# A change to a kernel

A Trainium2 kernel in Tile. Each change is traced through the code before it is run; then its result is given, and at the end why.

## The inputs

From the reference program:

~~~python
D_MODEL = 1024
BATCH = 1
SEQ = 1024
DEPTH = 1
D_RNN = 1024
RNN_HEADS = 16
RNN_HEAD_DIM = D_RNN // RNN_HEADS
CONV_WIDTH = 4
RG_C = 8.0
D_SGU = 1024
SGU_GROUPS = 8
SGU_GROUP_DIM = D_SGU // SGU_GROUPS
CHUNK = 128
IN_COLS = 2 * D_RNN + 2 * D_SGU + 2 * D_MODEL
SPLIT_POINTS = (D_RNN, 2 * D_RNN, 2 * D_RNN + D_SGU, 2 * D_RNN + 2 * D_SGU, 2 * D_RNN + 2 * D_SGU + D_MODEL)
D_FF = -(-8 * D_MODEL // (3 * 256)) * 256
EPS = 1e-6
kernel_name = "hybrid_rglru_chunked_sgu_gated_block"
_first_inputs = setup_inputs
_narrow_inputs = setup_inputs
~~~

The reference program's inputs, by name, type and shape:

~~~text
x: float32 [1, 1024, 1024]
norm_mix_g: float32 [1, 1024]
w_in: float32 [1, 1024, 6144]
conv_w: float32 [1, 4, 1024]
conv_b: float32 [1, 1024]
rg_wa: float32 [1, 16, 64, 64]
rg_ba: float32 [1, 16, 64]
rg_wx: float32 [1, 16, 64, 64]
rg_bx: float32 [1, 16, 64]
rg_lambda: float32 [1, 1024]
sgu_ln_g: float32 [1, 1024]
sgu_ln_b: float32 [1, 1024]
sgu_ws: float32 [1, 8, 128, 128]
sgu_bs: float32 [1, 8, 128]
w_proj_a: float32 [1, 1024, 1024]
w_proj_b: float32 [1, 1024, 1024]
w_out: float32 [1, 1024, 1024]
norm_ffn_g: float32 [1, 1024]
w_gate_up: float32 [1, 1024, 5632]
w_down: float32 [1, 2816, 1024]
norm_final_g: float32 [1024]
~~~

## The kernel

This version passes the check below.

~~~python
from contextlib import ExitStack
import concourse.bass as bass
import concourse.tile as tile
from concourse import mybir
from concourse.masks import make_identity
from concourse._compat import with_exitstack
F32 = mybir.dt.float32
F32R = mybir.dt.float32r
I32 = mybir.dt.int32
AF = mybir.ActivationFunctionType
ALU = mybir.AluOpType
P = 128
T = 1024
D = 1024
NT = T // P
NK = D // P
HALF = 512
CONV = 4
GROUPS = 8
DFF = 2816
NF = DFF // P
CHUNKS = [(0, 2)] + [(k, 4) for k in range(2, NF, 4)]
NCH = len(CHUNKS)
EPS = 1e-6
RG_C = 8.0
PV = {}
_o = 0
for _name, _n in (("conv_w", 32), ("conv_b", 8), ("ba", 8), ("bx", 8), ("ln_b", 8)):
    PV[_name] = (_o, _o + _n)
    _o += _n
NPV = _o
RNN_X, RNN_GATE, SGU_U, SGU_V, GATE_A, GATE_B = 0, 8, 16, 24, 32, 40
def hs(h):
    return slice(h * HALF, (h + 1) * HALF)
def ts(t):
    return slice(t * P, (t + 1) * P)
@with_exitstack
def block_kernel(ctx: ExitStack, tc: tile.TileContext, a: dict, out: bass.AP):
    nc = tc.nc
    act, dve, pool, pe = nc.scalar, nc.vector, nc.gpsimd, nc.tensor
    const = ctx.enter_context(tc.tile_pool(name="const", bufs=1))
    slots = ctx.enter_context(tc.tile_pool(name="slots", bufs=7))
    wpool = ctx.enter_context(tc.tile_pool(name="wpool", bufs=2))
    psum = ctx.enter_context(tc.tile_pool(name="psum", bufs=8, space=bass.MemoryType.PSUM))
    dram = ctx.enter_context(tc.tile_pool(name="dram", bufs=1, space=bass.MemoryType.DRAM))
    small = ctx.enter_context(tc.tile_pool(name="small", bufs=4))
    def blocks(name):
        return [[dram.tile([P, 4, HALF], F32, name=f"{name}{h}{kh}") for kh in range(2)] for h in range(2)]
    ya_d, yb_d, mb_d = blocks("ya_d"), blocks("yb_d"), blocks("mb_d")
    sga_d = [dram.tile([P, T], F32, name=f"sga_d{f}") for f in range(NK)]
    sgb_d = [dram.tile([P, T], F32, name=f"sgb_d{f}") for f in range(NK)]
    mix_d = [dram.tile([P, GROUPS // 2, T], F32, name=f"mix_d{q}") for q in range(2)]
    ff_d = [dram.tile([P, nk, T], F32, name=f"ff_d{c}") for c, (_, nk) in enumerate(CHUNKS)]
    def ps(name):
        return psum.tile([P, HALF], F32, name=name, tag="ps")
    def slot(name, shape=(P, 4, 2, HALF), dt=F32R):
        return slots.tile(list(shape), dt, name=name, tag="s")
    def split(hi, lo, src, eng=None):
        act.activation(hi, src, AF.Copy)
        (eng or dve).tensor_sub(lo, src, hi.bitcast(F32))
    def mm3(o, lh, ll, rh, rl, start, stop, **kw):
        pe.matmul(o, lh, rh, start=start, stop=False, **kw)
        pe.matmul(o, lh, rl, start=False, stop=False, **kw)
        pe.matmul(o, ll, rh, start=False, stop=stop, **kw)
    clock = [0]
    due = {}
    def later(n, fn):
        due.setdefault(clock[0] + n, []).append(fn)
    def tick():
        clock[0] += 1
        for fn in due.pop(clock[0], []):
            fn()
    loads, queue, where, left, ready = [], [], {}, [], {}
    state = {"load": 0, "next": 0, "limit": 0, "ahead": 5}
    def enqueue(ld, key, make):
        where[key] = len(queue)
        left[ld] += 1
        queue.append((ld, key, make))
    def new_load(src, nk=4):
        loads.append([src, nk, None])
        left.append(0)
        return len(loads) - 1
    def start_loads(upto=None):
        while state["load"] < (upto or len(loads)) and (state["load"] < 2 or left[state["load"] - 2] == 0):
            ld = loads[state["load"]]
            ld[2] = wpool.tile([P, 4, HALF], F32, name=f"wraw{state['load']}", tag="wraw")
            nc.sync.dma_start(ld[2][:, :ld[1]], ld[0])
            state["load"] += 1
    def pump(upto):
        while state["next"] < min(upto, len(queue)):
            start_loads()
            ld, key, make = queue[state["next"]]
            ready[key] = make(loads[ld][2])
            left[ld] -= 1
            state["next"] += 1
        start_loads()
    def weight(key):
        i = where[key]
        pump(i + 1)
        pump(min(i + 1 + state["ahead"], state["limit"]))
        return ready[key]
    def allow(n):
        state["limit"] = n
        pump(min(n, state["next"] + 1))
    def split_w(src, name, eng=None):
        hl = wpool.tile([P, 2, HALF], F32R, name=name, tag="whl", bufs=8)
        split(hl[:, 0], hl[:, 1], src, eng)
        return hl
    by_pool = [("wv0", 5), ("wv0", 7)]
    def plan_tm(name, src, nk, raws):
        for j in range(raws):
            ld = new_load(src[j], nk)
            for k in range(nk):
                key = (name, j * nk + k)
                enqueue(ld, key, lambda raw, k=k, key=key: split_w(raw[:, k], f"{key[0]}_{key[1]}",
                                                               pool if key in by_pool else None))
    LEFT = {"M1": "A11", "M2": "A12", "M3": "S4", "M4": "A22", "M5": "S1", "M6": "S2", "M7": "S3"}
    STEADY = ("M1", "M5", "M6", "M2", "M7", "M3", "M4")
    LATE = ("M1", "M2", "M5", "M6", "M3", "M7", "M4")
    NORMED = ("M1", "M2", "M6", "M5", "M7", "M3", "M4")
    cur, postponed = {"misc": None}, []
    def plan(names, srcs, order=STEADY):
        lds = [new_load(s) for s in srcs]
        for m in order:
            for name, ld in zip(names, lds):
                def make(raw, name=name, m=m):
                    dve = pool if name in () else nc.vector
                    b11, b21, b12, b22 = (raw[:, i] for i in range(4))
                    if m == "M1":
                        return split_w(b11, f"{name}_b11")
                    if m == "M2":
                        return split_w(b21, f"{name}_b21")
                    if m in ("M5", "M6") and (name, "t1") not in ready:
                        ready[(name, "t1")] = True
                        dve.tensor_sub(b11, b12, b11)
                        dve.tensor_sub(b12, b22, b12)
                    if m == "M6":
                        ready[(name, "b22")] = split_w(b22, f"{name}_b22")
                        dve.tensor_sub(b22, b22, b11)
                        return split_w(b22, f"{name}_t2")
                    if m == "M7":
                        return split_w(b12, f"{name}_t3")
                    if m == "M5":
                        return split_w(b11, f"{name}_t1")
                    if m == "M4":
                        dve.tensor_sub(b21, b21, b22)
                        return split_w(b21, f"{name}_t4")
                    return ready[(name, "b22")]
                enqueue(ld, (name, m), make)
    def wino(name, ops, c11, c21, c12, c22, c11_dst=None, order=STEADY):
        t = {}
        def u(n):
            t[n] = cur["misc"].tile([P, HALF], F32, name=f"{name}_{n}", tag="u", bufs=6)
            return t[n]
        def post(m):
            if m == "M1":
                act.activation(u("y1"), t["p1"], AF.Copy)
            elif m == "M2":
                d = t["y1"] if c11_dst is None else c11_dst
                dve.tensor_add(d, t["y1"], t["p3"])
                c11(d)
            elif m == "M5":
                act.activation(u("m5"), t["p2"], AF.Copy)
            elif m == "M6":
                act.activation(u("u2"), t["p1"], AF.Copy)
            elif m == "M7":
                dve.tensor_add(t["m5"], t["m5"], t["p1"])
                c22(t["m5"])
            elif m == "M3":
                dve.tensor_add(t["u2"], t["u2"], t["p2"])
                c12(t["u2"])
            else:
                c21(t["p1"])
        for m in order:
            w = weight((name, m))
            x = ops[LEFT[m]]
            p = {"M2": "p3", "M5": "p2", "M3": "p2"}.get(m, "p1")
            start, stop = m in ("M1", "M5", "M2"), m in ("M4", "M3", "M2")
            if start:
                t[p] = ps(f"{name}_{p}")
            for k in range(4):
                mm3(t[p], w[:, 0, ts(k)], w[:, 1, ts(k)], x[:, k, 0], x[:, k, 1], start and k == 0,
                    stop and k == 3, skip_group_check=True)
            if cur["misc"] is None:
                postponed.append(lambda m=m: post(m))
            else:
                post(m)
            yield
    def run(*gens, hooks=()):
        gens, i = list(gens), 0
        while gens:
            for g in list(gens):
                try:
                    next(g)
                except StopIteration:
                    gens.remove(g)
                    continue
                tick()
                if i < len(hooks) and hooks[i] is not None:
                    hooks[i]()
                i += 1
    def operands(st, name):
        ops = {}
        (a11, a12), (a21, a22) = st
        def put(key, src, ks):
            if key not in ops:
                ops[key] = slot(f"{name}_{key}")
            for k in ks:
                split(ops[key][:, k, 0], ops[key][:, k, 1], src[:, k])
        def each(eng, fn, o, x, y):
            for k in range(4):
                getattr(eng, fn)(o[:, k], x[:, k], y[:, k])
        lo, hi = (0, 1), (2, 3)
        res = [lambda: (put("A11", a11, lo + hi), each(pool, "tensor_sub", a11, a11, a21)),
               lambda: (put("A22", a22, lo + hi), each(pool, "tensor_add", a21, a21, a22)),
               None,
               lambda: put("A12", a12, lo),
               lambda: put("A12", a12, hi),
               lambda: put("S1", a21, lo),
               lambda: (put("S1", a21, hi), each(dve, "tensor_sub", a22, a22, a11)),
               lambda: (put("S2", a22, lo), each(pool, "tensor_sub", a12, a12, a22)),
               lambda: put("S2", a22, hi),
               lambda: put("S3", a11, lo),
               lambda: put("S3", a11, hi),
               None,
               lambda: put("S4", a12, lo),
               lambda: put("S4", a12, hi)]
        return ops, res
    for hf in range(2):
        plan_tm(f"wv{hf}", a["w_v"][2 * hf:2 * hf + 2], 4, 2)
    plan(["u0", "u1"], [a["w_u"][0], a["w_u"][1]], LATE)
    IN = ["r0", "u2", "r1", "u3", "r2", "g0", "r3", "g1", "r4", "g2", "r5", "g3", "r6", "g4", "r7", "g5", "g6", "g7"]
    for n in IN:
        plan([n], [a[f"w_{n[0]}"][int(n[1])]])
    for n in "ba":
        plan([f"p{n}0", f"p{n}1"], [a[f"w_p{n}"][0], a[f"w_p{n}"][1]])
        for q in (2, 3):
            plan([f"p{n}{q}"], [a[f"w_p{n}"][q]])
    for hf in range(2):
        plan_tm(f"wo{hf}", a["w_out"][2 * hf:2 * hf + 2], 4, 2)
    plan(["f0", "f1"], [a["w_gu"][0], a["w_gu"][1]], NORMED)
    for f in range(2, NF):
        plan([f"f{f}"], [a["w_gu"][f]])
    for c, (k, nk) in enumerate(CHUNKS):
        for hf in range(2):
            plan_tm(f"wd{c}{hf}", [a["w_down"][hf][:, k:k + nk]], nk, 1)
    pv = const.tile([P, NPV], F32, name="pv")
    eps_t = const.tile([P, 1], F32, name="eps_t")
    ident = const.tile([P, P], F32, name="ident")
    dve.memset(eps_t, EPS)
    make_identity(nc, ident)
    act.activation(small.tile([P, 1], F32, name="warm"), eps_t, AF.Gelu_apprx_tanh)
    def par(name, f):
        o = PV[name][0] + f
        return pv[:, o:o + 1]
    def rstd_of(var, scale, name):
        s = small.tile([P, 4], F32, name=name, tag="rstd")
        dve.tensor_scalar(s[:, 0:1], var, scale, EPS, ALU.mult, ALU.add)
        act.activation(s[:, 1:2], var, AF.Sqrt, scale=scale, bias=eps_t)
        dve.reciprocal(s[:, 1:2], s[:, 1:2])
        dve.scalar_tensor_tensor(s[:, 2:3], s[:, 0:1], s[:, 1:2], s[:, 1:2], ALU.mult, ALU.mult)
        dve.tensor_scalar(s[:, 2:3], s[:, 2:3], -0.5, 1.5, ALU.mult, ALU.add)
        dve.tensor_mul(s[:, 3:4], s[:, 2:3], s[:, 1:2])
        return s[:, 3:4]
    def rstd_early(var, scale, name):
        s = small.tile([P, 3], F32, name=name, tag="rstd")
        h, y, t = (s[:, i:i + 1] for i in range(3))
        dve.tensor_scalar(h, var, -0.5 * scale, -0.5 * EPS, ALU.mult, ALU.add)
        dve.tensor_scalar(y.bitcast(I32), h.bitcast(I32), -0.5, float(0x5F3759DF - 2 ** 22 - 2 ** 30),
                          ALU.mult, ALU.add)
        for _ in range(3):
            dve.scalar_tensor_tensor(t, y, y, h, ALU.mult, ALU.mult)
            dve.scalar_tensor_tensor(y, t, 1.5, y, ALU.add, ALU.mult)
        return y
    def transposed(src, name):
        res = []
        for q in range(2):
            tp = ps(f"{name}_t{q}")
            for j in range(4):
                pe.transpose(tp[:, ts(j)], src[q][:, ts(j)], ident)
            res.append(tp.rearrange("p (j t) -> p j t", j=4))
        return res
    def tm_half(acc, name, A, t, ks, free=0, inner={}):
        for k in ks:
            w = weight((name, k))
            x = A[t // 4][k // 4][:, k % 4, :, ts(t % 4)]
            mm3(acc, x[:, 0], x[:, 1], w[:, 0], w[:, 1], k == 0, k == NK - 1)
            if k < free:
                allow(state["limit"] + 1)
            if k in inner:
                inner[k]()
    state["limit"] = NK
    H = [[slot(f"h{h}{kh}") for kh in range(2)] for h in range(2)]
    tmp = slot("tmp", (P, 4, D), F32)
    with tc.tile_pool(name="phv", bufs=1) as wk:
        g_mix = tmp[:, 3]
        ws = wk.tile([P, GROUPS, 2, P], F32R, name="ws")
        shift = wk.tile([P, GROUPS, P], F32, name="shift")
        ones = wk.tile([P, P], F32R, name="ones", tag="vb", bufs=2)
        wraw = wk.tile([P, GROUPS, P], F32, name="ws_raw", tag="vn", bufs=2)
        bs_bc = wk.tile([P, GROUPS, P], F32, name="bs_bc", tag="vn", bufs=2)
        v0 = {}
        def x_load(t):
            for c in ((slice(0, HALF), slice(HALF, D)) if t == 0 else (slice(0, D),)):
                nc.sync.dma_start(tmp[:, t % 3, c], a["x"][ts(t), c])
        def x_norm(t):
            xt = tmp[:, t % 3]
            ssq = small.tile([P, 2], F32, name=f"rx{t}_ssq", tag="ssq")
            junk = ps(f"sq{t}")
            for i in range(2):
                act.activation(junk, xt[:, hs(i)], AF.Square, accum_out=ssq[:, i:i + 1])
            dve.tensor_add(ssq[:, 0:1], ssq[:, 0:1], ssq[:, 1:2])
            r = rstd_early(ssq[:, 0:1], 1.0 / D, f"rx{t}")
            for c in ((hs(0), hs(1)) if t == 0 else (slice(0, D),)):
                dve.scalar_tensor_tensor(xt[:, c], xt[:, c], r, g_mix[:, c], ALU.mult, ALU.mult)
        def x_fm(t):
            xt = tmp[:, t % 3]
            for kh, tp in enumerate(transposed((xt[:, hs(0)], xt[:, hs(1)]), f"hx{t}")):
                d = H[t // 4][kh][:, :, :, ts(t % 4)]
                split(d[:, :, 0], d[:, :, 1], tp)
                tps[kh] = tp
        ops = {n: slot(f"h_{n}") for n in ("S1", "S2")}
        tps = [None, None]
        def x_sums(t):
            c = ts(t % 4)
            st = wk.tile([P, 2, HALF], F32, name=f"xs{t}", tag="vn", bufs=2)
            s1, s2 = (st[:, i].rearrange("p (k t) -> p k t", k=4) for i in range(2))
            act.activation(s1, tps[0], AF.Copy)
            dve.tensor_add(s1, s1, tps[1])
            a11 = H[0][0][:, :, :, c].bitcast(F32)
            pool.tensor_sub(s2, s1, a11[:, :, 0])
            pool.tensor_sub(s2, s2, a11[:, :, 1])
            split(ops["S1"][:, :, 0, c], ops["S1"][:, :, 1, c], s1, pool)
            later(1, lambda: split(ops["S2"][:, :, 0, c], ops["S2"][:, :, 1, c], s2, pool))
        def gelu_v0(t, acc):
            v0[t] = wk.tile([P, HALF], F32, name=f"va{t}", tag="va", bufs=8)
            act.activation(v0[t], acc, AF.Gelu_apprx_tanh)
        def ws_split():
            pool.affine_select(wraw, wraw, pattern=[[0, GROUPS], [1, P]], compare_op=ALU.is_ge, fill=0.0,
                               base=0, channel_multiplier=-1)
            act.activation(ones, ident, AF.Copy, scale=0.0, bias=1.0)
            split(ws[:, :, 0], ws[:, :, 1], wraw, pool)
        def ws_sums():
            for q in range(2):
                rs = ps(f"rs{q}")
                pe.matmul(rs, ones, ws[:, 4 * q:4 * q + 4, 0], start=True, stop=False)
                pe.matmul(rs, ones, ws[:, 4 * q:4 * q + 4, 1], start=False, stop=True)
                for j in range(4):
                    g = 4 * q + j
                    dve.scalar_tensor_tensor(shift[:, g], rs[:, ts(j)], par("ln_b", g), bs_bc[:, g],
                                             ALU.mult, ALU.add)
        x_load(0)
        nc.sync.dma_start(g_mix, a["norm_mix_g"].to_broadcast([P, D]))
        start_loads(1)
        x_load(1)
        start_loads()
        x_load(2)
        nc.sync.dma_start(pv, a["pv"])
        nc.sync.dma_start(wraw, a["ws"])
        nc.sync.dma_start(bs_bc, a["sgu_bs"].rearrange("a (g t) -> a g t", g=GROUPS).to_broadcast([P, GROUPS, P]))
        x_norm(0)
        x_fm(0)
        x_load(3)
        x_norm(1)
        prev = None
        for t in range(NT):
            if 0 < t < NT - 2:
                x_norm(t + 2)
            acc = ps(f"pv0{t}")
            tm_half(acc, "wv0", H, t, range(NK), free=NK * (t == NT - 1),
                    inner={0: {5: lambda: x_norm(2), 7: lambda: x_fm(1)}, NT - 1: {}}.get(t, {3: lambda: x_fm(t + 1)}))
            if 3 <= t < NT - 1:
                x_sums(t + 1)
            if t % 2:
                gelu_v0(t - 1, prev)
                gelu_v0(t, acc)
            if t and t + 3 < NT:
                x_load(t + 3)
            if t == 1:
                ws_split()
            if t == 2:
                ws_sums()
            prev = acc
            tick()
        ops.update({"A11": H[0][0], "A12": H[0][1], "A22": H[1][1], "S3": H[1][0], "S4": slot("h_S4")})
        diffs = {}
        def difference(key, x, y, k):
            d = diffs[key, k] = wk.tile([P, HALF], F32, name=f"h_{key}{k}", tag="va", bufs=8)
            pool.tensor_sub(d, x[:, k, 0].bitcast(F32), y[:, k, 0].bitcast(F32))
            pool.tensor_add(d, d, x[:, k, 1].bitcast(F32))
            pool.tensor_sub(d, d, y[:, k, 1].bitcast(F32))
        def difference_split(key, k, eng=None):
            split(ops[key][:, k, 0], ops[key][:, k, 1], diffs[key, k], eng)
        lng = [ps(f"ln_g{i}") for i in range(2)]
        row = wk.tile([P, D], F32, name="ln_g_row", tag="vn", bufs=2)
        nc.sync.dma_start(row, a["ln_g"].to_broadcast([P, D]))
        for i in range(2):
            act.activation(lng[i], row[:, hs(i)], AF.Copy)
        v1, stats, vn = {}, {}, {}
        def v_stats(t, acc):
            v1[t] = wk.tile([P, HALF], F32, name=f"vb{t}", tag="vb", bufs=2)
            act.activation(v1[t], acc, AF.Gelu_apprx_tanh)
            st = small.tile([P, 2, 6], F32, name=f"st{t}", tag="bnst")
            dve.bn_stats(st[:, 0], v0[t])
            dve.bn_stats(st[:, 1], v1[t])
            mv = small.tile([P, 2], F32, name=f"mv{t}", tag="bnmv")
            dve.bn_aggr(mv, st)
            stats[t] = mv
        def v_norm(t):
            mv = stats[t]
            stats[t] = rstd_early(mv[:, 1:2], 1.0, f"rv{t}")
            for src, g in zip((v0[t], v1[t]), lng):
                dve.scalar_tensor_tensor(src, src, mv[:, 0:1], g, ALU.subtract, ALU.mult)
        def v_split(t):
            vn[t] = []
            for q, src in enumerate((v0[t], v1[t])):
                x = wk.tile([P, 2, HALF], F32R, name=f"vn{t}{q}", tag="vn", bufs=2)
                act.activation(x[:, 0], src, AF.Identity, scale=stats[t])
                dve.scalar_tensor_tensor(x[:, 1], src, stats[t], x[:, 0].bitcast(F32), ALU.mult, ALU.subtract)
                vn[t].append(x)
        def v_mix(t):
            for i in range(4):
                g = 2 * i
                x = vn[t][i // 2]
                mx = ps(f"mx{t}{i}").rearrange("p (j s t) -> p j s t", j=2, s=2)
                for j in range(2):
                    c = ts((g + j) % 4)
                    pe.matmul(mx[:, j], x[:, 0, c], ws[:, g + j], start=True, stop=False, skip_group_check=True)
                    pe.matmul(mx[:, j, 0], x[:, 1, c], ws[:, g + j, 0], start=False, stop=True, skip_group_check=True)
                mt = wk.tile([P, 2, P], F32, name=f"mt{t}{i}", tag="mt", bufs=4)
                act.activation(mt, mx[:, :, 1], AF.Copy)
                pool.tensor_add(mt, mt, shift[:, g:g + 2])
                dve.tensor_add(mt, mt, mx[:, :, 0])
                nc.sync.dma_start(mix_d[i // 2][:, g % 4:g % 4 + 2, ts(t)], mt)
        ms = tc.manual_schedule(engines={mybir.EngineType.Pool, mybir.EngineType.Activation})
        ms.__enter__()
        for t in range(NT):
            acc = ps(f"pv1{t}")
            if t == 0:
                state["limit"] = 2 * NK
            tm_half(acc, "wv1", H, t, range(NK), free=2 * (t == NT - 1))
            if t > 1:
                v_mix(t - 2)
            v_stats(t, acc)
            if t:
                v_split(t - 1)
            v_norm(t)
            if 2 <= t < 6:
                difference("S4", ops["A12"], ops["S2"], t - 2)
            if 4 <= t < 8:
                difference_split("S4", t - 4)
            tick()
        state["limit"] = where[("wo0", NK - 1)] + 1
        res = {}
        def call(n, i):
            return lambda c: res[n][i](c)
        U = {n: wino(n, ops, *(call(n, i) for i in range(4)), order=LATE) for n in ("u0", "u1")}
        state["ahead"] = 3
        def head(n):
            next(U[n])
            tick()
        def s3(k):
            difference("S3", ops["A11"], H[1][0], k)
        head("u0")
        s3(0)
        head("u1")
        v_mix(6)
        v_split(7)
        s3(1)
        head("u0")
        s3(2)
        head("u1")
        v_mix(7)
        s3(3)
        head("u0")
        head("u1")
        for k in range(4):
            difference_split("S3", k, None)
    def new_misc(name):
        cur["pool"] = tc.tile_pool(name=name, bufs=1, side="right")
        cur["misc"] = cur["pool"].__enter__()
    def end_misc():
        cur["pool"].__exit__(None, None, None)
        cur["misc"] = None
    def u_tile(name, tag="u"):
        return cur["misc"].tile([P, HALF], F32, name=name, tag=tag, bufs=6 if tag == "u" else 1)
    def load(dst, src):
        nc.sync.dma_start(dst, src)
    def store(dst, src):
        nc.sync.dma_start(dst, src)
    ms.__exit__(None, None, None)
    new_misc("misc1")
    with tc.tile_pool(name="phr", bufs=2) as wk:
        def u_out(q, h, j):
            g = 2 * q + j
            def fn(c):
                if q < 2:
                    m = wk.tile([P, HALF], F32, name=f"mix{g}{h}", tag=("th", "xc")[q])
                else:
                    m = u_tile(f"mix{g}{h}")
                load(m, mix_d[g // 4][:, g % 4, hs(h)])
                act.activation(c, c, AF.Gelu_apprx_tanh)
                y = m if h > j else c
                dve.tensor_mul(y, m, c)
                store(yb_d[h][g // 4][:, g % 4], y)
            return fn
        def u_outs(q):
            return [u_out(q, *x) for x in ((0, 0), (1, 0), (0, 1), (1, 1))]
        for q in range(2):
            res[f"u{q}"] = u_outs(q)
        for fn in postponed:
            fn()
        postponed.clear()
        state["ahead"] = 5
        run(U["u0"], U["u1"])
        lam = wk.tile([P, 8], F32, name="lam", bufs=1)
        load(lam, a["lam"])
        sp = {n: wk.tile([P, 8], F32, name=f"sp_{n}", bufs=1) for n in ("e", "z", "z2", "p", "m", "c4", "c8")}
        act.activation(sp["e"], lam, AF.Abs)
        act.activation(sp["e"], sp["e"], AF.Exp, scale=-1.0)
        dve.tensor_scalar(sp["z"], sp["e"], 2.0, None, ALU.add)
        dve.reciprocal(sp["z"], sp["z"])
        dve.tensor_mul(sp["z"], sp["z"], sp["e"])
        dve.tensor_mul(sp["z2"], sp["z"], sp["z"])
        dve.tensor_scalar(sp["p"], sp["z2"], 1.0 / 17, None, ALU.mult)
        for c in (15, 13, 11, 9, 7, 5, 3):
            dve.scalar_tensor_tensor(sp["p"], sp["p"], 1.0 / c, sp["z2"], ALU.add, ALU.mult)
        dve.scalar_tensor_tensor(sp["p"], sp["p"], 1.0, sp["z"], ALU.add, ALU.mult)
        dve.tensor_scalar(sp["m"], lam, -1.0, 0.0, ALU.mult, ALU.max)
        dve.scalar_tensor_tensor(sp["p"], sp["p"], 2.0, sp["m"], ALU.mult, ALU.add)
        dve.tensor_scalar(sp["c4"], sp["p"], RG_C / 2, None, ALU.mult)
        dve.tensor_scalar(sp["c8"], sp["p"], -RG_C, None, ALU.mult)
        def gate_pair(f):
            kept = []
            def out_(h, d, last=False):
                def fn(c):
                    kept.append((c, d[f][:, hs(h)], last))
                    if last:
                        for c, to, in_psum in kept:
                            y = u_tile(f"sg{f}") if in_psum else c
                            act.activation(y, c, AF.Sigmoid)
                            store(to, y)
                return fn
            return wino(f"g{f}", ops, out_(0, sga_d), out_(1, sga_d, True), out_(0, sgb_d), out_(1, sgb_d))
        def rnn_pair(f):
            graw = wk.tile([P, 2, P], F32, name=f"graw{f}", tag="graw", bufs=1)
            load(graw, a["rg_w"][f])
            wg = wk.tile([P, 2, 2, P], F32R, name=f"wg{f}", tag="wg", bufs=1)
            split(wg[:, 0], wg[:, 1], graw)
            xr = wk.tile([P, CONV - 1 + T], F32, name=f"xr{f}", tag="xr", bufs=1)
            pool.memset(xr[:, :CONV - 1], 0.0)
            xc, xs, acc, r, i, q = {}, {}, {}, {}, {}, {}
            gg = wk.tile([P, 2, HALF], F32, name=f"gg{f}", tag="gg", bufs=1)
            pre = {}
            def conv(h, c):
                if h == 1:
                    act.activation(xr[:, CONV - 1 + HALF:], c, AF.Copy)
                o = xc[h] = wk.tile([P, HALF], F32, name=f"xc{f}{h}", tag="xc")
                act.activation(o, c, AF.Identity, scale=par("conv_w", CONV * f + CONV - 1), bias=par("conv_b", f))
                for k in range(CONV - 1):
                    dve.scalar_tensor_tensor(o, xr[:, h * HALF + k:h * HALF + k + HALF],
                                             par("conv_w", CONV * f + k), o, ALU.mult, ALU.add)
                later(1, lambda: parts(h))
                later(4, lambda: gates(h))
            def parts(h):
                xs[h] = wk.tile([P, 2, HALF], F32R, name=f"xs{f}{h}", tag="xs", bufs=1)
                split(xs[h][:, 0], xs[h][:, 1], xc[h])
            def gates(h):
                for n in range(2):
                    acc[h, n] = ps(f"pgt{f}{h}{n}")
                    mm3(acc[h, n], wg[:, 0, n], wg[:, 1, n], xs[h][:, 0], xs[h][:, 1], True, True)
                if h == 1:
                    later(1, sigmoids)
            def sigmoids():
                for h in range(2):
                    for n, d in enumerate((r, i)):
                        d[h] = wk.tile([P, HALF], F32, name=f"gt{f}{h}{n}", tag=f"gt{n}")
                        act.activation(d[h], acc[h, n], AF.Sigmoid, bias=par("bx" if n else "ba", f))
                later(1, decays)
            def decays():
                for h in range(2):
                    q[h] = wk.tile([P, HALF], F32, name=f"th{f}{h}", tag="th")
                    act.activation(q[h], r[h], AF.Tanh, scale=sp["c4"][:, f:f + 1])
                    act.activation(r[h], r[h], AF.Exp, scale=sp["c8"][:, f:f + 1])
                    pool.tensor_mul(i[h], i[h], xc[h])
                later(1, factors)
            def factors():
                for h in range(2):
                    dve.scalar_tensor_tensor(q[h], r[h], 1.0, q[h], ALU.add, ALU.mult)
                    dve.scalar_tensor_tensor(r[h], q[h], 2.0, q[h], ALU.subtract, ALU.mult)
                    pool.tensor_scalar(q[h], q[h], -1.0, 1.0, ALU.mult, ALU.add)
                later(1, roots)
            def roots():
                for h in range(2):
                    act.activation(r[h], r[h], AF.Sqrt, scale=-1.0)
                later(1, scan)
            def scan():
                for h in range(2):
                    dve.tensor_mul(i[h], i[h], r[h])
                    dve.tensor_tensor_scan(xc[h], q[h], i[h], xc[0][:, HALF - 1:] if h else 0.0, ALU.mult, ALU.add)
                    dve.tensor_mul(gg[:, h], gg[:, h], xc[h])
                    store(ya_d[h][f // 4][:, f % 4], gg[:, h])
            def gate(h):
                def fn(c):
                    pre[h] = c
                    if len(pre) == 2:
                        for k in range(2):
                            act.activation(gg[:, k], pre[k], AF.Gelu_apprx_tanh)
                return fn
            return wino(f"r{f}", ops, lambda c: conv(0, c), lambda c: conv(1, c), gate(0), gate(1),
                        c11_dst=xr[:, CONV - 1:CONV - 1 + HALF])
        for n in IN[:IN.index("g5") + 1]:
            k = int(n[1])
            run({"r": rnn_pair, "g": gate_pair, "u": lambda q: wino(f"u{q}", ops, *u_outs(q))}[n[0]](k))
    stg = ctx.enter_context(tc.tile_pool(name="stg", bufs=4))
    def staged(src, name):
        st = [[None, None], [None, None]]
        for kh in range(2):
            for h in range(2):
                st[h][kh] = stg.tile([P, 4, HALF], F32, name=f"{name}{h}{kh}", tag="stg")
                load(st[h][kh], src[h][kh])
        return st
    st = staged(yb_d, "st_b")
    run(gate_pair(6))
    opsb, pieces = operands(st, "yb")
    run(gate_pair(7), hooks=pieces[:7])
    class Gates:
        def __init__(self, which, d, pairs, depth, tag):
            self.todo = [(f"s{which}{2 * q + j}{h}", d[2 * q + j][:, hs(h)])
                         for h, j in ((0, 0), (1, 1), (0, 1), (1, 0)) for q in pairs]
            self.tag, self.tiles = tag, []
            for _ in range(depth):
                self.ahead()
        def ahead(self):
            if self.todo:
                name, src = self.todo.pop(0)
                g = u_tile(name, self.tag)
                load(g, src)
                self.tiles.append((name, g))
        def take(self, name):
            n, g = self.tiles.pop(0)
            assert n == name
            return g
    def proj(which, q, ops, gates, post):
        def out_(h, j):
            def fn(c):
                f = 2 * q + j
                g = gates().take(f"s{which}{f}{h}")
                y = g if h > j else c
                dve.tensor_mul(y, g, c)
                post(h, f, y)
                gates().ahead()
            return fn
        return wino(f"p{which}{q}", ops, out_(0, 0), out_(1, 0), out_(0, 1), out_(1, 1))
    def run_proj(which, pairs, ops, d, post, hooks=()):
        zipped = len(pairs) > 1
        box = []
        def gates():
            return box[0]
        gens = [proj(which, q, ops, gates, post) for q in pairs]
        box.append(Gates(which, d, pairs, 1 if zipped else 2, "sg" if zipped else "u"))
        run(*gens, hooks=hooks)
    def to_mb(h, f, g):
        store(mb_d[h][f // 4][:, f % 4], g)
    run_proj("b", (0, 1), opsb, sgb_d, to_mb, hooks=pieces[7:])
    st = staged(ya_d, "st_a")
    opsa, pieces = operands(st, "ya")
    run_proj("b", (2,), opsb, sgb_d, to_mb)
    run_proj("b", (3,), opsb, sgb_d, to_mb, hooks=pieces[:7])
    mrg = []
    def to_merged(h, f, g):
        if not mrg:
            mrg.extend(staged(mb_d, "mrg"))
        m = mrg[h][f // 4][:, f % 4]
        dve.tensor_add(m, m, g)
    run_proj("a", (0, 1), opsa, sga_d, to_merged, hooks=pieces[7:])
    run_proj("a", (2,), opsa, sga_d, to_merged)
    A = [[None, None], [None, None]]
    def merged_part(h, kh, ks):
        if A[h][kh] is None:
            A[h][kh] = slot(f"m{h}{kh}")
        for k in ks:
            split(A[h][kh][:, k, 0], A[h][kh][:, k, 1], mrg[h][kh][:, k])
    run_proj(
        "a", (3,), opsa, sga_d, to_merged,
        hooks=[lambda: merged_part(0, 0, range(4)), lambda: merged_part(1, 0, range(4)),
               lambda: merged_part(0, 1, (0, 1)), lambda: merged_part(1, 1, (0, 1)),
               lambda: (merged_part(0, 1, (2,)), merged_part(1, 1, (3,))), lambda: merged_part(0, 1, (3,)),
               lambda: merged_part(1, 1, (2,))])
    X2 = []
    for i in range(4):
        b = stg.tile([P, 2, D], F32, name=f"x2_{i}", tag="stg")
        load(b, a["x"][2 * i * P:(2 * i + 2) * P, :].rearrange("(j p) d -> p j d", p=P))
        X2 += [b[:, 0], b[:, 1]]
    order = [0, 4, 1, 5, 2, 6, 3, 7]
    for i in range(0, NT, 4):
        acc = {t: ps(f"po0{t}") for t in order[i:i + 4]}
        for ks in (range(4), range(4, 8)):
            for t in acc:
                tm_half(acc[t], "wo0", A, t, ks, free=NK * (t == order[-1]))
                tick()
        for t in acc:
            dve.tensor_add(X2[t][:, hs(0)], X2[t][:, hs(0)], acc[t])
    opsf = {"A11": A[0][0], "A12": A[0][1], "A22": A[1][1], "S3": A[1][0]}
    for n in ("S1", "S2", "S4"):
        opsf[n] = slot(f"f_{n}")
    state["limit"] = where[("wo1", NK - 1)] + 1
    gain = [u_tile(f"g_ffn{i}") for i in range(2)]
    for i in range(2):
        load(gain[i], a["norm_ffn_g"][:, hs(i)].to_broadcast([P, HALF]))
    held = {}
    def temp(n, t):
        return u_tile(f"{n}_{t}", "sg" if n == "t3" else "u").rearrange("p (k t) -> p k t", k=4)
    def rms2(t, junk):
        ssq = small.tile([P, 2], F32, name=f"rf{t}_ssq", tag="ssq")
        for i in range(2):
            act.activation(junk, X2[t][:, hs(i)], AF.Square, accum_out=ssq[:, i:i + 1])
        dve.tensor_add(ssq[:, 0:1], ssq[:, 0:1], ssq[:, 1:2])
        return rstd_of(ssq[:, 0:1], 1.0 / D, f"rf{t}")
    def norm2(t, r):
        hn = held["hn"] = [u_tile(f"hf{t}{i}") for i in range(2)]
        for i in range(2):
            dve.scalar_tensor_tensor(hn[i], X2[t][:, hs(i)], r, gain[i], ALU.mult, ALU.mult)
    def fm2(t):
        x1, x2 = transposed(held["hn"], f"h2{t}")
        c = ts(t % 4)
        def put(key, src, eng=None):
            split(opsf[key][:, :, 0, c], opsf[key][:, :, 1, c], src, eng)
        if t < 4:
            put("A11", x1)
            put("A12", x2)
            held["pair"] = (x1, x2)
            return lambda: None
        a11, a12 = held["pair"]
        t21 = temp("t21", t)
        act.activation(t21, x1, AF.Copy)
        t3 = temp("t3", t)
        dve.tensor_sub(t3, a11, t21)
        dve.tensor_add(t21, t21, x2)
        t2 = temp("t2", t)
        dve.tensor_sub(t2, t21, a11)
        put("S2", t2)
        def rest():
            put("S1", t21, pool)
            put("S3", t3, pool)
            dve.tensor_sub(t2, a12, t2)
            put("A22", x2)
            put("S4", t2, pool)
        return rest
    pend = None
    for n, t in enumerate(order):
        acc = ps(f"po1{t}")
        tm_half(acc, "wo1", A, t, range(NK), free=2 * (n == NT - 1))
        dve.tensor_add(X2[t][:, hs(1)], X2[t][:, hs(1)], acc)
        r = rms2(t, acc)
        rest = fm2(pend) if pend is not None else lambda: None
        norm2(t, r)
        rest()
        pend = t
        tick()
    state["limit"] = len(queue)
    res.clear()
    U = {n: wino(n, opsf, *(call(n, i) for i in range(4)), order=NORMED) for n in ("f0", "f1")}
    head("f0")
    head("f1")
    fm2(pend)()
    def ff_outs(f):
        sl, up = {}, {}
        def done(h):
            if h in up and h in sl:
                dve.tensor_mul(up[h], up[h], sl[h])
                c = (f + 2) // 4
                store(ff_d[c][:, f - CHUNKS[c][0], hs(h)], up[h])
        def gate(h):
            def fn(c):
                act.activation(c, c, AF.Silu)
                sl[h] = c
                done(h)
            return fn
        def upf(h):
            def fn(c):
                up[h] = c
                done(h)
            return fn
        return gate(0), gate(1), upf(0), upf(1)
    for f in range(2):
        res[f"f{f}"] = ff_outs(f)
    run(U["f0"], U["f1"])
    for f in range(2, NF - 1):
        run(wino(f"f{f}", opsf, *ff_outs(f)))
    ffp = {}
    def ff_load(c):
        nk = CHUNKS[c][1]
        raw = slot(f"fraw{c}", (P, 4, T), F32)
        load(raw[:, :nk], ff_d[c])
        ffp[c] = (raw, {}, nk)
    def ff_split(c, i):
        raw, y, nk = ffp[c]
        h, k = divmod(i, nk)
        if h > 1:
            return
        if k == 0:
            y[h] = slot(f"fhl{c}{h}")
        split(y[h][:, k, 0], y[h][:, k, 1], raw[:, k, hs(h)])
    run(wino(f"f{NF - 1}", opsf, *ff_outs(NF - 1)),
        hooks=[lambda: ff_load(0), None, None] + [lambda i=i: ff_split(0, i) for i in range(4)])
    end_misc()
    g_fin = None
    for c in range(NCH):
        nk = ffp[c][2]
        last = c == NCH - 1
        y = ffp[c][1]
        if not last:
            ff_load(c + 1)
        else:
            g_fin = slot("g_fin", (P, 4, D), F32)
            load(g_fin[:, 0], a["norm_final_g"].to_broadcast([P, D]))
        order = [(t, hf) for hf in range(2) for t in range(NT)]
        if last:
            order = [(t, hf) for t in range(NT) for hf in range(2)]
        for n, (t, hf) in enumerate(order):
            acc = ps(f"pd{c}{t}{hf}")
            for k in range(nk):
                x, w = y[t // 4][:, k, :, ts(t % 4)], weight((f"wd{c}{hf}", k))
                mm3(acc, x[:, 0], x[:, 1], w[:, 0], w[:, 1], k == 0, k == nk - 1)
            dve.tensor_add(X2[t][:, hs(hf)], X2[t][:, hs(hf)], acc)
            tick()
            if not last and n >= 4:
                ff_split(c + 1, n - 4)
            if last:
                o = g_fin[:, 1 + t % 3]
                if hf == 0:
                    ssq = small.tile([P, 2], F32, name=f"ro{t}_ssq", tag="ssq")
                act.activation(o[:, hs(hf)], X2[t][:, hs(hf)], AF.Square, accum_out=ssq[:, hf:hf + 1])
                if hf == 1:
                    dve.tensor_add(ssq[:, 0:1], ssq[:, 0:1], ssq[:, 1:2])
                    r = rstd_of(ssq[:, 0:1], 1.0 / D, f"ro{t}")
                    for cs in ((hs(0), hs(1)) if t == NT - 1 else (slice(0, D),)):
                        dve.scalar_tensor_tensor(o[:, cs], X2[t][:, cs], r, g_fin[:, 0, cs], ALU.mult, ALU.mult)
                        nc.sync.dma_start(out[ts(t), cs], o[:, cs])
def _layout(inputs):
    import numpy as np
    f = {k: np.ascontiguousarray(np.asarray(v)) for k, v in inputs.items()}
    def pairs(w, first, second):
        b = w.reshape(2, 4, P, -1, P).transpose(3, 2, 0, 1, 4)
        return np.stack([b[first], b[second]], axis=2).reshape(len(first), P, 4, HALF)
    def tm(w):
        return w.reshape(2, 4, P, 2, HALF).transpose(3, 0, 2, 1, 4).reshape(4, P, 4, HALF)
    def ch(v):
        return v.reshape(-1, P).T
    w_in = f["w_in"][0]
    n8, even = np.arange(NK), np.arange(0, NK, 2)
    ff = np.arange(NF)
    arrays = {
        "x": f["x"][0],
        "w_r": pairs(w_in, RNN_X + n8, RNN_GATE + n8),
        "w_u": pairs(w_in, SGU_U + even, SGU_U + 1 + even),
        "w_g": pairs(w_in, GATE_A + n8, GATE_B + n8),
        "w_v": tm(w_in[:, SGU_V * P:(SGU_V + 8) * P]),
        "w_pa": pairs(f["w_proj_a"][0], even, even + 1),
        "w_pb": pairs(f["w_proj_b"][0], even, even + 1),
        "w_out": tm(f["w_out"][0]),
        "w_gu": pairs(f["w_gate_up"][0], ff, NF + ff),
        "w_down": f["w_down"][0].reshape(NF, P, 2, HALF).transpose(2, 1, 0, 3),
        "norm_mix_g": f["norm_mix_g"][:1],
        "norm_ffn_g": f["norm_ffn_g"][:1],
        "norm_final_g": f["norm_final_g"][None],
        "ln_g": f["sgu_ln_g"][:1],
        "sgu_bs": f["sgu_bs"].reshape(1, -1),
        "ws": f["sgu_ws"][0].transpose(2, 0, 1),
    }
    conv = f["conv_w"][0].reshape(CONV, NK, P).transpose(2, 1, 0).reshape(P, CONV * NK)
    arrays["lam"] = ch(f["rg_lambda"][0])
    arrays["pv"] = np.concatenate(
        [conv] + [ch(f[n][0].reshape(-1)) for n in ("conv_b", "rg_ba", "rg_bx", "sgu_ln_b")],
        axis=1)
    rg = np.zeros((NK, 2, 64, 2, 2, 64), np.float32)
    for n, name in enumerate(("rg_wa", "rg_wx")):
        w = f[name][0].reshape(NK, 2, 64, 64)
        for h in range(2):
            rg[:, h, :, n, h, :] = w[:, h]
    arrays["rg_w"] = rg.reshape(NK, P, 2, P)
    return {k: np.ascontiguousarray(v) for k, v in arrays.items()}
def kernel(**inputs):
    import numpy as _np
    import concourse.bacc as _bacc
    import concourse.tile as _tile
    from concourse import mybir as _mybir
    from concourse.bass_utils import run_bass_kernel_spmd as _run
    nc = _bacc.Bacc("TRN2", target_bir_lowering=False, num_devices=1)
    arrays, aps = {}, {}
    for name, v in _layout(inputs).items():
        arrays[f"in_{name}_dram"] = v
        aps[name] = nc.dram_tensor(f"in_{name}_dram", v.shape, _mybir.dt.from_np(v.dtype), kind="ExternalInput").ap()
    o = nc.dram_tensor("out_dram", (T, D), _mybir.dt.from_np(_np.dtype("float32")), kind="ExternalOutput").ap()
    with _tile.TileContext(nc) as tc:
        block_kernel(tc, aps, o)
    r = _run(nc, [arrays], core_ids=[0])
    return r.results[0]["out_dram"].reshape(1, T, D)
~~~

## The check

Each version is built for the chip and then run in the instruction-level simulator with its race detector on. The run must end, and the outputs must be finite and agree with the reference within bounds. A version can fail by a data race, a semaphore race, a deadlock, NaN or inf, wrong values, a read of memory that it has not written, or a refusal by the build. The simulator fills memory that was never written with NaN and refuses most reads of bytes that still belong to an earlier tile. Tile gives a tile its slot at its first write; tiles of one tag take their slots in the order in which the code first writes them, while other ready work may be reordered; a deadlock over slots is found when the kernel is built.

## Change 1, to the kernel above

~~~diff
--- before.py
+++ after.py
@@ -19,8 +19,9 @@
 GROUPS = 8
 DFF = 2816
 NF = DFF // P
-CHUNKS = [(0, 2)] + [(k, 4) for k in range(2, NF, 4)]
-NCH = len(CHUNKS)
+KD = NF // 2
+CHUNKS = [(0, 4), (4, 4), (8, 3)]
+FF_ORDER = [f + j * KD for f in range(KD) for j in range(2)]
 EPS = 1e-6
 RG_C = 8.0
 PV = {}
@@ -50,7 +51,10 @@
     sga_d = [dram.tile([P, T], F32, name=f"sga_d{f}") for f in range(NK)]
     sgb_d = [dram.tile([P, T], F32, name=f"sgb_d{f}") for f in range(NK)]
     mix_d = [dram.tile([P, GROUPS // 2, T], F32, name=f"mix_d{q}") for q in range(2)]
-    ff_d = [dram.tile([P, nk, T], F32, name=f"ff_d{c}") for c, (_, nk) in enumerate(CHUNKS)]
+    x2_d = [dram.tile([P, 2, D], F32, name=f"x2_d{i}") for i in range(NT // 2)]
+    DL = {"A11": 0, "A12": 1, "A22": 2, "A21": 3, "S1": 4, "S2": 5, "S3": 6, "S4": 7}
+    ffa_d = [dram.tile([P, nk, 3, HALF], F32, name=f"ffa_d{c}") for c, (_, nk) in enumerate(CHUNKS)]
+    ffs_d = [dram.tile([P, nk, 4, HALF], F32, name=f"ffs_d{c}") for c, (_, nk) in enumerate(CHUNKS)]
     def ps(name):
         return psum.tile([P, HALF], F32, name=name, tag="ps")
     def slot(name, shape=(P, 4, 2, HALF), dt=F32R):
@@ -238,12 +242,32 @@
             plan([f"p{n}{q}"], [a[f"w_p{n}"][q]])
     for hf in range(2):
         plan_tm(f"wo{hf}", a["w_out"][2 * hf:2 * hf + 2], 4, 2)
-    plan(["f0", "f1"], [a["w_gu"][0], a["w_gu"][1]], NORMED)
-    for f in range(2, NF):
-        plan([f"f{f}"], [a["w_gu"][f]])
-    for c, (k, nk) in enumerate(CHUNKS):
-        for hf in range(2):
-            plan_tm(f"wd{c}{hf}", [a["w_down"][hf][:, k:k + nk]], nk, 1)
+    FF = [f"f{f}" for f in FF_ORDER]
+    plan(FF[:2], [a["w_gu"][f] for f in FF_ORDER[:2]], NORMED)
+    for n, f in zip(FF[2:], FF_ORDER[2:]):
+        plan([n], [a["w_gu"][f]])
+    wd = []
+    def down_right(m, k):
+        def b(i):
+            i = i * KD + k
+            return wd[i // 8][:, i % 8]
+        if m == "M2":
+            DENG[0].tensor_sub(b(0), b(2), b(0))
+            DENG[1].tensor_sub(b(2), b(3), b(2))
+        if m == "M6":
+            t2 = wd[5][:, 4 + k % 4]
+            DENG[2].tensor_sub(t2, b(3), b(0))
+            DENG[3].tensor_sub(b(1), b(1), t2)
+            return split_w(t2, f"d_t2{k}")
+        return split_w(b({"M1": 0, "M2": 1, "M5": 0, "M7": 2, "M3": 3, "M4": 1}[m]), f"d_{m}{k}")
+    DENG = (pool, pool, pool, pool)
+    for m in NORMED:
+        i = DL[LEFT[m]]
+        for c, (k0, nk) in enumerate(CHUNKS):
+            ld = new_load((ffa_d if i < 3 else ffs_d)[c][:, :, i % 4], nk)
+            for k in range(nk):
+                enqueue(ld, ("dn", m, k0 + k), lambda raw, k=k, k0=k0, m=m: (split_w(raw[:, k], f"dl_{m}{k0 + k}"),
+                                                                             down_right(m, k0 + k)))
     pv = const.tile([P, NPV], F32, name="pv")
     eps_t = const.tile([P, 1], F32, name="eps_t")
     ident = const.tile([P, P], F32, name="ident")
@@ -755,22 +779,38 @@
         r = rms2(t, acc)
         rest = fm2(pend) if pend is not None else lambda: None
         norm2(t, r)
+        store(x2_d[t // 2][:, t % 2], X2[t])
         rest()
         pend = t
         tick()
     state["limit"] = len(queue)
     res.clear()
-    U = {n: wino(n, opsf, *(call(n, i) for i in range(4)), order=NORMED) for n in ("f0", "f1")}
-    head("f0")
-    head("f1")
+    U = {n: wino(n, opsf, *(call(n, i) for i in range(4)), order=NORMED) for n in FF[:2]}
+    for n in FF[:2]:
+        head(n)
     fm2(pend)()
+    duo = {}
     def ff_outs(f):
         sl, up = {}, {}
+        k, second = f % KD, f // KD
+        def sums():
+            A, S = duo.pop(k)
+            a11, a12, a22, a21 = (A[:, i] for i in range(4))
+            pool.tensor_add(S[:, 0], a21, a22)
+            pool.tensor_sub(S[:, 2], a11, a21)
+            pool.tensor_sub(S[:, 1], S[:, 0], a11)
+            pool.tensor_sub(S[:, 3], a12, S[:, 1])
+            c = k // 4
+            store(ffa_d[c][:, k % 4], A[:, :3])
+            store(ffs_d[c][:, k % 4], S)
         def done(h):
             if h in up and h in sl:
-                dve.tensor_mul(up[h], up[h], sl[h])
-                c = (f + 2) // 4
-                store(ff_d[c][:, f - CHUNKS[c][0], hs(h)], up[h])
+                if k not in duo:
+                    duo[k] = [stg.tile([P, 4, HALF], F32, name=f"ff{k}{n}", tag="stg") for n in "as"]
+                dve.tensor_mul(duo[k][0][:, (h and 3 - second) or second], up[h], sl[h])
+                count[k] = count.get(k, 0) + 1
+                if count[k] == 4:
+                    sums()
         def gate(h):
             def fn(c):
                 act.activation(c, c, AF.Silu)
@@ -783,61 +823,88 @@
                 done(h)
             return fn
         return gate(0), gate(1), upf(0), upf(1)
-    for f in range(2):
-        res[f"f{f}"] = ff_outs(f)
-    run(U["f0"], U["f1"])
-    for f in range(2, NF - 1):
-        run(wino(f"f{f}", opsf, *ff_outs(f)))
-    ffp = {}
-    def ff_load(c):
-        nk = CHUNKS[c][1]
-        raw = slot(f"fraw{c}", (P, 4, T), F32)
-        load(raw[:, :nk], ff_d[c])
-        ffp[c] = (raw, {}, nk)
-    def ff_split(c, i):
-        raw, y, nk = ffp[c]
-        h, k = divmod(i, nk)
-        if h > 1:
-            return
-        if k == 0:
-            y[h] = slot(f"fhl{c}{h}")
-        split(y[h][:, k, 0], y[h][:, k, 1], raw[:, k, hs(h)])
-    run(wino(f"f{NF - 1}", opsf, *ff_outs(NF - 1)),
-        hooks=[lambda: ff_load(0), None, None] + [lambda i=i: ff_split(0, i) for i in range(4)])
+    count = {}
+    for n, f in zip(FF[:2], FF_ORDER):
+        res[n] = ff_outs(f)
+    run(U[FF[0]], U[FF[1]])
+    for n, f in zip(FF[2:-1], FF_ORDER[2:-1]):
+        run(wino(n, opsf, *ff_outs(f)))
+    def wd_load(i):
+        wd.append(slot(f"wd{i}", (P, 8, HALF), F32))
+        for j in range(2 * i, min(2 * i + 2, KD)):
+            load(wd[i][:, 4 * (j % 2):4 * (j % 2) + 4], a["w_down"][:, 4 * j:4 * j + 4])
+    state["limit"] = where[("dn", "M1", 3)]
+    run(wino(FF[-1], opsf, *ff_outs(FF_ORDER[-1]), order=STEADY),
+        hooks=[lambda: wd_load(0), None, None, lambda: wd_load(1), lambda: wd_load(2), lambda: wd_load(3)])
     end_misc()
-    g_fin = None
-    for c in range(NCH):
-        nk = ffp[c][2]
-        last = c == NCH - 1
-        y = ffp[c][1]
-        if not last:
-            ff_load(c + 1)
+    state["limit"] = len(queue)
+    state["ahead"] = 2
+    wd_load(4)
+    wd_load(5)
+    X2 = []
+    for i in range(4):
+        b = stg.tile([P, 2, D], F32, name=f"x3_{i}", tag="stg")
+        load(b, x2_d[i])
+        X2 += [b[:, 0], b[:, 1]]
+    g_fin = slot("g_fin", (P, 4, D), F32)
+    load(g_fin[:, 0], a["norm_final_g"].to_broadcast([P, D]))
+    banks = {}
+    ssq = {}
+    def add(bank, t, hf):
+        dve.tensor_add(X2[t][:, hs(hf)], X2[t][:, hs(hf)], bank)
+    def square(t, hf):
+        if t not in ssq:
+            ssq[t] = small.tile([P, 2], F32, name=f"ro{t}_ssq", tag="ssq_out", bufs=NT)
+        act.activation(g_fin[:, 1 + t % 3, hs(hf)], X2[t][:, hs(hf)], AF.Square, accum_out=ssq[t][:, hf:hf + 1])
+    def finish(t):
+        o = g_fin[:, 1 + t % 3]
+        dve.tensor_add(ssq[t][:, 0:1], ssq[t][:, 0:1], ssq[t][:, 1:2])
+        r = rstd_of(ssq[t][:, 0:1], 1.0 / D, f"ro{t}")
+        for cs in ((hs(0), hs(1)) if t == NT - 1 else (slice(0, D),)):
+            dve.scalar_tensor_tensor(o[:, cs], X2[t][:, cs], r, g_fin[:, 0, cs], ALU.mult, ALU.mult)
+            nc.sync.dma_start(out[ts(t), cs], o[:, cs])
+    def evacuate(m, i):
+        b = banks[{"M2": "p3", "M5": "p2", "M3": "p2"}.get(m, "p1")][i]
+        if m in ("M1", "M2"):
+            add(b, i, 0)
+        elif m in ("M6", "M3"):
+            add(b, i, 1)
+        elif m in ("M5", "M7"):
+            add(b, 4 + i, 1)
         else:
-            g_fin = slot("g_fin", (P, 4, D), F32)
-            load(g_fin[:, 0], a["norm_final_g"].to_broadcast([P, D]))
-        order = [(t, hf) for hf in range(2) for t in range(NT)]
-        if last:
-            order = [(t, hf) for t in range(NT) for hf in range(2)]
-        for n, (t, hf) in enumerate(order):
-            acc = ps(f"pd{c}{t}{hf}")
-            for k in range(nk):
-                x, w = y[t // 4][:, k, :, ts(t % 4)], weight((f"wd{c}{hf}", k))
-                mm3(acc, x[:, 0], x[:, 1], w[:, 0], w[:, 1], k == 0, k == nk - 1)
-            dve.tensor_add(X2[t][:, hs(hf)], X2[t][:, hs(hf)], acc)
+            add(b, 4 + i, 0)
+        if m == "M2":
+            square(i, 0)
+        elif m == "M3":
+            square(i, 1)
+            later(2, lambda: finish(i))
+        elif m == "M7":
+            later(12 + i, lambda: square(4 + i, 1))
+        elif m == "M4":
+            square(4 + i, 0)
+            finish(4 + i)
+    for m in NORMED:
+        p = {"M2": "p3", "M5": "p2", "M3": "p2"}.get(m, "p1")
+        start, stop = m in ("M1", "M5", "M2"), m in ("M4", "M3", "M2")
+        if start:
+            banks[p] = [ps(f"d_{m}{i}") for i in range(4)]
+        def part(k, i):
+            x, w = weight(("dn", m, k))
+            mm3(banks[p][i], x[:, 0, ts(i)], x[:, 1, ts(i)], w[:, 0], w[:, 1], start and k == 0,
+                stop and k == KD - 1, skip_group_check=True)
+        whole = KD - 3 if m == "M4" else KD
+        for k in range(whole):
+            for i in range(4):
+                part(k, i)
             tick()
-            if not last and n >= 4:
-                ff_split(c + 1, n - 4)
-            if last:
-                o = g_fin[:, 1 + t % 3]
-                if hf == 0:
-                    ssq = small.tile([P, 2], F32, name=f"ro{t}_ssq", tag="ssq")
-                act.activation(o[:, hs(hf)], X2[t][:, hs(hf)], AF.Square, accum_out=ssq[:, hf:hf + 1])
-                if hf == 1:
-                    dve.tensor_add(ssq[:, 0:1], ssq[:, 0:1], ssq[:, 1:2])
-                    r = rstd_of(ssq[:, 0:1], 1.0 / D, f"ro{t}")
-                    for cs in ((hs(0), hs(1)) if t == NT - 1 else (slice(0, D),)):
-                        dve.scalar_tensor_tensor(o[:, cs], X2[t][:, cs], r, g_fin[:, 0, cs], ALU.mult, ALU.mult)
-                        nc.sync.dma_start(out[ts(t), cs], o[:, cs])
+        for i in range(4):
+            for k in range(whole, KD):
+                part(k, i)
+            if m == "M4":
+                tick()
+                evacuate(m, i)
+            else:
+                later(i, lambda i=i, m=m: evacuate(m, i))
 def _layout(inputs):
     import numpy as np
     f = {k: np.ascontiguousarray(np.asarray(v)) for k, v in inputs.items()}
@@ -861,7 +928,7 @@
         "w_pb": pairs(f["w_proj_b"][0], even, even + 1),
         "w_out": tm(f["w_out"][0]),
         "w_gu": pairs(f["w_gate_up"][0], ff, NF + ff),
-        "w_down": f["w_down"][0].reshape(NF, P, 2, HALF).transpose(2, 1, 0, 3),
+        "w_down": f["w_down"][0].reshape(NF, P, 2, HALF).transpose(1, 2, 0, 3).reshape(P, 2 * NF, HALF),
         "norm_mix_g": f["norm_mix_g"][:1],
         "norm_ffn_g": f["norm_ffn_g"][:1],
         "norm_final_g": f["norm_final_g"][None],
~~~

### Trace

1. Hunks.
- Constants: `KD` = 11, `CHUNKS` (0,4),(4,4),(8,3), `FF_ORDER` = 0,11,1,12,…,10,21.
- DRAM: `ff_d` is replaced by `x2_d`, `ffa_d` [P,nk,3,512] and `ffs_d` [P,nk,4,512].
- Plan: FF weights in the new order; `down_right` works on `wd` on GpSimd; queue keys `("dn", m, k)`, two "whl" tiles each.
- `wo1` loop: `X2[t]` is stored to `x2_d`.
- `ff_outs`: products go to `duo` tiles (tag "stg"); `sums` forms S1..S4 and stores.
- Tail: `wd0..5` and `g_fin` (tag "s"), `X2` reloaded, PSUM groups p1/p2/p3 of four banks, tag "ssq_out", evacuation through `later`.
- Layout: `w_down` becomes [P,44,512].

2. Left operands. `(h and 3 - second) or second` gives 0, 1 for h=0 and 3, 2 for h=1, matching `a11, a12, a22, a21`. S[0]=a21+a22, S[2]=a11−a21, S[1]=S[0]−a11, S[3]=a12−S[1]. `DL` maps S1..S4 to 4..7, so `i % 4` picks 0..3, and A11, A12, A22 pick 0..2 of `A[:, :3]`. All GpSimd operands are in SBUF. `dve.tensor_mul` has at most one PSUM input, `sl[1]`.

3. Right operands. The `w_down` index is hf·22+f, so `b(0..3)` = b11, b21, b12, b22 at i·11+k. In NORMED order:
- M1 splits b11.
- M2 writes b12−b11 into `b(0)` and b22−b12 into `b(2)`, and splits b21.
- M6 forms t2 = b22−t1 and `b(1)` = b21−t2.
- M5, M7, M3, M4 split t1, t3, b22, t4.
Does the scratch `wd[5][:, 4 + k % 4]` hit loaded data? `wd_load(5)` runs j=10 only (`min(12, 11)`), rows 0..3, indices 40..43. Rows 4..7 are free and are written before they are read.

4. Early pumping. Does `make` use `wd[0]` before it exists? With `ahead` 5, `weight(f21,M1)` at index i0 pumps below i0+6, and M5 below i0+7. The first "dn" entry, i0+7, is reached at M6, after hook 0 ran `wd_load(0)`. Is `ffa_d[2]` loaded before k=10 is stored? That load needs `left` of the first dn load at 0, which means entry (dn,M1,3). `state["limit"] = where[("dn", "M1", 3)]` excludes that entry until the run ends, which closes it.

5. Slots.
- Tag "s" (7): `opsf` holds 7. A11 frees after M1 (wd0). S1, S2, A12, S3 are free by hooks 3..5. wd4, wd5 and `g_fin` bring the count to 7.
- Tag "whl" (8): at `weight(f21,M7)` the live tiles are t3, b22, t4 plus 6 dn tiles, 9 in all. The ninth waits for M7's matmuls, which need only t3, S3 and the earlier copy of p1, so no cycle forms. With `ahead` 2 at most 6 are live.
- Tag "stg" (4): the old X2 tiles free after their stores; `duo` takes 2 per k.
- PSUM: p1+p3 = 8 banks; p2 at M5 needs p3, whose readers are traced during M6.

6. SBUF bytes per partition: slots 114688, wraw 16384, whl 32768, stg 32768, misc 6·2048+2048 = 14336, const 256+32+512 = 800, small 128+128+128+256+128 = 768 at 32-byte padding. The sum is 212512; "ssq_out" adds 8·32 = 256, giving 212768. The Trainium skill, SBUF page, gives about 208 KiB usable, so the margin that remains is very small. It fits, narrowly.

7. Bank contents. p1 = M1, +M6, +M7, +M4; p2 = M5, +M3; p3 = M2.
- C11 gets M1 and M2.
- C12 gets M1+M6 and M5+M3.
- C22 gets M5 and M1+M6+M7.
- C21 gets the final p1.
The algebra holds. A deferred read of p1 after M1 is traced during M2, which writes p3. The banks alternate likewise for M6→M5, M5→M7, M7→M3 and M3→M4, so no deferred read sees the next product.

8. The deferral. `later(n, fn)` files under `due[clock[0] + n]`. `tick` does `clock[0] += 1` and then `due.pop(clock[0], [])`. After the k loop of M1 the clock stands at some c, already popped. `later(i, lambda i=i, m=m: evacuate(m, i))` files i=0,1,2,3 under c, c+1, c+2, c+3. The next tick pops c+1. Is c ever popped again? The clock only rises and no line flushes `due`. So `evacuate(m, 0)` is never traced for M1, M2, M6, M5, M7 and M3. Only M4 calls `evacuate(m, i)` directly.

9. What is lost for i=0.
- Tile 0: no `add`, no `square(0, ·)`, no `finish(0)`. Rows 0..127 of `out` are never written.
- Tile 4: the adds into half 1 (M5, M7) are missing, and `later(12 + i, lambda: square(4 + i, 1))` is never filed.
- Unread banks p2[0] and p3[0] have only writers and are released after them, so no slot deadlock arises.

10. M4 at i=0. `add(b, 4, 0)` runs, then `square(4, 0)` finds 4 not in `ssq`, creates `ssq[4]` [P,2] and writes `accum_out=ssq[t][:, 0:1]`. No Python KeyError occurs. `finish(4)` then runs `dve.tensor_add(ssq[t][:, 0:1], ssq[t][:, 0:1], ssq[t][:, 1:2])`. Column 1 of `ssq[4]` has no writer under any name. The tag has 8 slots and only 7 tiles (t=1..7), so these bytes were never written in this kernel. The read is of unwritten SBUF; its value would be NaN and would pass through `rstd_of` into rows 512..639.

11. The other tiles. `finish(1..3)` fires at M4 ticks 3..5, after both squares. `square(4+i, 1)` fires 12+2i ticks after M7 ends, which is M4 ticks 3, 5, 7 (M3 has 11 ticks), before `finish(5..7)` at ticks 10..12. The shared `g_fin[:, 1 + t % 3]` rows are ordered as accesses of one tile. These tiles are complete.

12. Weighing. The build should succeed, with the narrow margin of step 6 as a small risk of refusal. The dropped `later(0, …)` is certain on every schedule. Its first effect in the run is the read of `ssq[4][:, 1:2]`, never written, in `finish(4)`. NaN in rows 512..639 and the unwritten rows 0..127 come after it, and would be the report if the read itself went unflagged. The forecast is a failure by a read of unwritten memory.

Verdict before the run: it reads memory that it has not written, or goes out of bounds (chance of passing: 2 in 100).

### Result

The version read memory that it had not written, or went out of bounds.

~~~text
RuntimeError: Attempt to read data for sbuf tensor ro4_ssq_11274 (id: 1206) accessed memory that's uninitialized
~~~

## Trying a fix

Steps 8 to 10 found it. The message's `ro4_ssq` is `ssq[4]`: its column 1 stays unwritten because `later(0, ...)` drops `evacuate("M7", 0)`, which would have filed `square(4, 1)`. The repair gives every deferral a delay of at least one tick; the other printed `later` calls already do.

~~~diff
--- before.py
+++ after.py
@@ -905,5 +905,5 @@
                 evacuate(m, i)
             else:
-                later(i, lambda i=i, m=m: evacuate(m, i))
+                later(i + 1, lambda i=i, m=m: evacuate(m, i))
 def _layout(inputs):
     import numpy as np
~~~

Evacuations now fall on ticks 1 to 4 of the next product, before its 11 or 12 ticks end and before their banks are written again. `square(4 + i, 1)` falls on M4 ticks 2, 4, 6, 8, ahead of `finish(4)` after tick 9; `finish(0..3)` falls on ticks 3 to 6. Nothing stays in `due`, and no tile size changes. What remains is a wrong value or race that the early stop hid, which the recount does not show. Chance of passing: 90 in 100.

The patched version passed the check.

The run confirms that the added tick lets the version build, finish and match the reference; the patched version was not run on a chip. The patch cures the fault: the six lost evacuations are traced again. It gives up no part of the change; the deferred evacuations of `i` = 1 to 3 are traced one tick later than before. Calling `evacuate(m, 0)` directly would be another place to mend.

## Why change 1 failed

The rule that decides the case comes from the code: `tick` raises the clock before it pops, so a function filed with no delay lies under a key already passed, and its instructions never enter the program. Before the change, every call of the helper used a delay of 1 or 4, which kept these lines clear of that key. A chip would be harmed too (not run): the instructions are absent, so rows 0..127 of `out` stay unwritten and rows 512..639 are wrong.

The trace in hindsight. Step 8 decided the case by following the clock through `later` and `tick`; steps 9 and 10 carried that to what is lost and to the tensor in the message. The tick counts of step 11 hold for the failing version. Step 6 took its limit from the skill page, which gives it as approximate, and its 32-byte padding from no printed line: the build shows that the tiles fit, not that the padding is as assumed. The build also bears out step 9, that the unread banks cause no slot deadlock. The first result settles that the read itself is flagged before any NaN is reported, and the pass of the patched version that no second fault lay behind it in this check.

To carry over. When a change defers tracing through a counter-keyed helper such as `later`, run the helper by hand for the smallest delay, and check that each filed key is still popped by a later `tick`. Then find the traced writer of every column that a directly called reader uses.
